# A change to a kernel

A Trainium2 kernel in Tile. Each change is traced through the code before it is run; then its result is given, and at the end why.

## The inputs

From the reference program:

~~~python
D_MODEL = 1024
BATCH = 1
SEQ = 512
DEPTH = 1
HG_HEADS = 8
HG_DK = 128
HG_DV = D_MODEL // HG_HEADS
HG_CHUNK = 32
NSA_HEADS = 8
NSA_GROUPS = 2
NSA_REP = NSA_HEADS // NSA_GROUPS
NSA_DK = 128
NSA_DV = 128
CMP_BLOCK = 32
CMP_STRIDE = 16
CMP_HIDDEN = 128
SLC_BLOCK = 64
SLC_TOPK = 16
WINDOW = 512
Q_BLOCK = 64
FORCE_SCORE = 1e4
REL_BUCKETS = 32
REL_MAX_DIST = 128
N_GROUPS = 4
EXP_PER_GROUP = 8
N_EXPERTS = N_GROUPS * EXP_PER_GROUP
TOPK_IN_GROUP = 2
D_EXPERT = D_MODEL // 2
MOE_BLOCK = 128
ALPHA = (2 * DEPTH) ** 0.25
BETA = (8 * DEPTH) ** -0.25
SPLITS = (HG_HEADS * HG_DK, HG_HEADS * HG_DK, HG_HEADS * HG_DV, HG_HEADS * HG_DV,
          NSA_HEADS * NSA_DK,
          NSA_GROUPS * NSA_DK, NSA_GROUPS * NSA_DV,
          NSA_GROUPS * NSA_DK, NSA_GROUPS * NSA_DV,
          NSA_GROUPS * NSA_DK, NSA_GROUPS * NSA_DV,
          3 * NSA_HEADS, D_MODEL, D_MODEL)
D_IN = sum(SPLITS)
CHUNK = 64
N_MIXERS = 4
N_HEADS = 16
HEAD_DIM = D_MODEL // N_HEADS
def setup_inputs(seed=0):
    out = dict(first_inputs(seed))
    for name, value in second_inputs(seed + 1).items():
        if name != "x":
            out[name + "_2"] = value
    return out
def setup_inputs(seed=0):
    import zlib
    import numpy as np
    out = dict(_drawn_inputs(seed))
    spreads = {}
    factors = {'b_in': 5.6,
     'hg_lb_logits': 4.167,
     'hg_norm_w': 4.765,
     'cmp_pos_k': 8.0,
     'cmp_w1_k': 3.786,
     'cmp_b1_k': 64.0,
     'cmp_w2_k': 4.246,
     'cmp_pos_v': 6.76,
     'cmp_b1_v': 34.875,
     'rel_bias': 3.037,
     'router_grp_b': 22.815,
     'router_exp_b': 16.789}
    for name, (base, spread) in spreads.items():
        noise = np.random.default_rng([zlib.crc32(name.encode()), seed]).standard_normal(out[name].shape)
        drawn = base * np.exp(spread * noise) if base else spread * noise
        out[name] = __import__('jax').numpy.asarray(drawn.astype(out[name].dtype))
    for name, factor in factors.items():
        out[name] = (out[name] * factor).astype(out[name].dtype)
    return out
~~~

## The kernel

This version passes the check below. Parts that the changes do not touch are left out, as marked.

~~~python
import math
from contextlib import ExitStack, contextmanager
import numpy as np
import concourse.bass as bass
import concourse.tile as tile
from concourse import mybir
from concourse.masks import make_identity
F32 = mybir.dt.float32
F32R = mybir.dt.float32r
BF = mybir.dt.bfloat16
I32 = mybir.dt.int32
U8 = mybir.dt.uint8
# ... lines 13 to 15 left out
PSUM = bass.MemoryType.PSUM
# ... lines 17 to 25 left out
    def tile(self, shape, dtype, **kw):
        size = 4 * math.prod(shape[1:])
        n = self.least or (64 if size >= 512 else None)
        return self.pool.tile(shape, dtype, align_bytes=n, **kw)
# ... lines 30 to 33 left out
def consts(g, pool, wpool):
# ... lines 35 to 37 left out
    g.ones = pool.tile([128, 128], F32, name="ones")
    nc.gpsimd.memset(g.ones, 1.0)
# ... lines 40 to 43 left out
    g.ws = WS(g, wpool, 3, 4)
class Parts:
    def __init__(self, tiles, h):
        self.tiles, self.h = tiles, h
    def __getitem__(self, ix):
        return self.tiles[ix[1] // self.h][(ix[0], ix[1] % self.h) + ix[2:]]
class WS:
# ... lines 51 to 58 left out
    def half(self, rv, a, b, pin=None):
# ... lines 60 to 63 left out
        with tc.issue_after(pin[0].ins) if pin else ExitStack():
            self.last_hi = nc.scalar.activation(hi, rv, AF.Copy)
        with tc.issue_after(pin[1].ins) if pin else ExitStack():
            self.last = nc.vector.tensor_tensor(lo, rv, hi.bitcast(F32), op=ALU.subtract)
# ... lines 68 to 74 left out
def mm3(nc, ps, terms):
    n = len(terms)
    for i, (lh, ll, rh, rl) in enumerate(terms):
        nc.tensor.matmul(ps, lh, rh, start=(i == 0), stop=False)
        nc.tensor.matmul(ps, lh, rl, start=False, stop=False)
        last = nc.tensor.matmul(ps, ll, rh, start=False, stop=(i == n - 1))
    return last
# ... lines 82 to 84 left out
        for ps, t in zip(pss, terms):
# ... lines 86 to 89 left out
def split(g, hi, lo, src, tmp=None):
    g.nc.scalar.activation(hi, src, AF.Copy)
# ... lines 92 to 102 left out
def transposed(g, pool, pp, x, dg, sc, sh, hi, lo, ptags):
    nc = g.nc
    for k0 in range(0, 8, len(ptags)):
        ps = [pp.tile([128, 4, 128], F32, name="tps", tag=t, bufs=b) for t, b in ptags[:8 - k0]]
        for i in range(4):
            for k, p in enumerate(ps):
# ... lines 109 to 149 left out
def route_state(g, pool):
    nc = g.nc
    r = g.route = G()
    r.row = pool.tile([128, 2, 4], F32, name="row")
# ... lines 154 to 157 left out
    r.at = pool.tile([128, 32], I32, name="at")
    r.obase = pool.tile([128, 1], F32, name="obase")
    r.pidx = iota(g, pool, [128, 1], [[0, 1]], "pidx", 1)
class Front:
    def __init__(self, g, pool, work, pp, ptags, x1d, cols, mods, w_rg, w_re, b_rg, b_re):
        nc = g.nc
        self.g, self.pool, self.work, self.pp, self.ptags, self.x1d = g, pool, work, pp, ptags, x1d
# ... lines 165 to 194 left out
    def sums(self):
        nc, g = self.g.nc, self.g
        for k in range(8):
            nc.tensor.matmul(self.lps[:, 4:6], g.ones, self.w_r[:, k], start=(k == 0), stop=(k == 7))
        nc.vector.tensor_copy(self.uv[:, 0], self.lps[:, 4])
        nc.vector.tensor_tensor(self.uv[:, 1], self.lps[:, 5], self.b_r, op=ALU.add)
    def logits(self, i, x):
        g, pool, pp = self.g, self.work, self.pp
# ... lines 203 to 221 left out
    def high(self, i, x, n):
# ... lines 223 to 225 left out
        nc.scalar.activation(g.nhi[:, i], n, AF.Copy)
# ... lines 227 to 233 left out
def router(g, f, pp, ptag, pbufs):
# ... lines 235 to 257 left out
    m1, _, oh1 = first_max(ing, 8, "a")
    in2 = rp.tile([128, 4, 8], F32, name="in2")
    nc.vector.scalar_tensor_tensor(in2, oh1, -3e38, ing, op0=ALU.mult, op1=ALU.add)
    m2, _, oh2 = first_max(in2, 8, "b")
    OH = rp.tile([128, 2, 4, 32], F32, name="OH")
    for j, oh in enumerate((oh1, oh2)):
# ... lines 264 to 281 left out
    nc.vector.tensor_tensor_scan(cum, g.ones[:, 0:32], nb, 0.0, op0=ALU.mult, op1=ALU.add)
# ... lines 283 to 292 left out
    nc.vector.tensor_reduce(r.row, OH, axis=AX.X, op=ALU.add)
    def rest(pool):
        x, ok, dx = (rp.tile([128, 1], F32, name=n) for n in ("swx", "swo", "swd"))
        le, at = gt[:, :, 0], gt[:, :, 1]
# ... lines 297 to 301 left out
        nc.vector.tensor_scalar(x, x, -float(SWAP), ok, op0=ALU.add, op1=ALU.mult)
        nc.vector.tensor_scalar(dx, x, -1.0, None, op0=ALU.mult)
        nc.vector.tensor_scalar(x, x, float(SWAP), None, op0=ALU.add)
        nc.vector.tensor_scalar(at, r.iot[:, 0:32], x, None, op0=ALU.is_equal)
        nc.vector.scalar_tensor_tensor(at, r.iot[:, 0:32], float(SWAP), at, op0=ALU.is_equal, op1=ALU.subtract)
# ... lines 307 to 314 left out
        for q, first in enumerate((x64, 64.0 * SWAP)):
            nc.vector.tensor_scalar(ro, r.row, first, None, op0=ALU.subtract)
# ... lines 317 to 319 left out
        nc.vector.scalar_tensor_tensor(r.row, ro, dx, r.row, op0=ALU.mult, op1=ALU.add)
        nc.vector.tensor_scalar(x64, ok, -64.0, 64.0, op0=ALU.mult, op1=ALU.add)
        nc.vector.tensor_scalar(ro, r.row, 2047.5, None, op0=ALU.is_gt)
        nc.vector.scalar_tensor_tensor(r.row, ro, x64, r.row, op0=ALU.mult, op1=ALU.add)
        nc.vector.tensor_copy(r.rowi, r.row)
# ... lines 325 to 347 left out
class Stream:
    def __init__(self, g, w1, w3, w2):
        self.g, self.w, self.raws, self.ring, self.n, self.regs = g, (w1, w3, w2), {}, [], 0, {}
# ... lines 351 to 367 left out
    def fetch(self, e, j, h):
        if (e, j, h) in self.raws:
# ... lines 370 to 372 left out
        sync, ws = self.g.nc.sync, self.g.ws
        kind, n = self.place()
        if kind == "parts":
            t = [ws.pool.tile([128, 1024], F32, tag=x, name=x + "raw", bufs=ws.nhi) for x in ("whi", "wlo")]
            for q in range(2):
                self.last = sync.dma_start(t[q], v[:, 1024 * q:1024 * q + 1024])
        else:
            u = (ws.raw(1, 2048)[:, 0] if kind == "raw" else
                 kind.tile([128, 2048], F32, tag="xraw", name="xraw", bufs=n))
            self.last = sync.dma_start(u, v)
            t = [u[:, 0:1024], u[:, 1024:2048]]
        self.raws[e, j, h] = t
UP = ((0, 0), (1, 0), (0, 1), (1, 1))
def t2_early(g, pool, w1, w3, w2):
    st = g.stream = Stream(g, w1, w3, w2)
    st.add(pool, 5)
    st.add("raw", g.ws.nraw)
# ... lines 390 to 392 left out
def t2_ahead(g):
    st = g.stream
    for n in LATE:
        st.add(g.es2.enter_context(sbuf(g.tc, name="t2late%d" % n, bufs=1, side="right", reuse_waits="tile")), n)
    st.add("parts", g.ws.nhi)
# ... lines 398 to 400 left out
def t2(g, yscr, x1d, g2, ln2g_, ln2b_, ahead):
    nc, tc, ws, r, st = g.nc, g.tc, g.ws, g.route, g.stream
    alloc, raws = st.alloc, st.raws
    es = g.es2
    with es:
        pp = es.enter_context(tc.tile_pool(name="t2p", bufs=1, space=PSUM))
        ee = es.enter_context(ExitStack())
        eg = ee.enter_context(sbuf(tc, name="t2g", bufs=1, side="right"))
        def gather(nblk, base, between=None):
            n = nblk * 64
            rb = eg.tile([128, 2, 4], F32, name="rb", tag="rb", bufs=2)
            if isinstance(base, int):
                nc.vector.tensor_scalar(rb, r.row, float(-base), None, op0=ALU.add)
            else:
                nc.vector.tensor_scalar(rb, r.row, base, None, op0=ALU.subtract)
            oh = eg.tile([128, 4, n], F32R, name="oh", tag="oh%d" % nblk, bufs=1)
            for i in range(4):
                o1 = eg.tile([128, 256], F32, name="o1", tag="o1", bufs=1)[:, :n]
                nc.vector.tensor_scalar(o1, r.iot[:, :n], rb[:, 0, i:i + 1], None, op0=ALU.is_equal)
                last = nc.vector.scalar_tensor_tensor(oh[:, i], r.iot[:, :n], rb[:, 1, i:i + 1], o1,
                                                      op0=ALU.is_equal, op1=ALU.add)
            if between is not None:
                with tc.issue_after(last.ins):
                    between()
            xg = eg.tile([128, 8 * nblk, 64], F32, name="xg", tag="xg%d" % nblk, bufs=2 if nblk > 1 else 1)
            def step(s):
# ... lines 427 to 434 left out
                for k in range(8 // nblk):
                    dst, src = xg[:, 8 * s + k * nblk:8 * s + k * nblk + nblk], ps[:, k * nblk:k * nblk + nblk]
                    sc, sh = (g.cols2[:, q, 8 // nblk * s + k:8 // nblk * s + k + 1] for q in range(2))
                    if k % 2:
                        nc.vector.tensor_scalar(dst, src, sc, sh, op0=ALU.mult, op1=ALU.add)
                    else:
                        nc.scalar.activation(dst, src, AF.Identity, scale=sc, bias=sh)
            return xg.rearrange("p (k b) n -> p k b n", b=nblk), step
        def up(xs, raw, together=True):
            pss = [pp.tile([128, 512], F32, name="A", tag="A", bufs=3) for _ in xs]
# ... lines 445 to 466 left out
        def down(sgs, raw, stores):
            yps = [pp.tile([128, 512], F32, name="yp", tag="yp", bufs=2) for _ in sgs]
# ... lines 469 to 476 left out
            for yp, store in zip(yps, stores):
# ... lines 478 to 481 left out
                else:
                    for nh in range(2):
                        p = slice(64 * nh, 64 * nh + 64)
# ... lines 485 to 498 left out
        def store_at(row):
            if row == 29 * 64:
                return y29.append
            if 1920 <= row < 2048:
                return ylast[row - 1920:row - 1856]
            return lambda y: nc.gpsimd.dma_start(yscr[row:row + 64].rearrange("r (h n) -> h r n", h=2), y)
        xgs, y29 = {}, []
        def raw(e):
            def get(j, h):
                st.fetch(e, j, h)
                return raws.pop((e, j, h))
# ... lines 510 to 522 left out
        def onehot_last():
            rb = eg.tile([128, 2, 4], F32, name="rb", tag="rb", bufs=2)
            nc.vector.tensor_scalar(rb, r.row, -30.0 * 64, None, op0=ALU.add)
            oh = eg.tile([128, 4, 128], F32, name="ohl", tag="oh4", bufs=1)
            for i in range(4):
                o1 = eg.tile([128, 256], F32, name="o1", tag="o1", bufs=1)[:, 0:128]
                for j, t in enumerate((o1, oh[:, i])):
# ... lines 530 to 539 left out
        def late():
            xa, yy, last = [], [], []
            DG = alloc()[:, 0:1024].rearrange("p (i n) -> p i n", n=128)
# ... lines 543 to 545 left out
            def go(f, **kw):
                with tc.issue_after(last[-1].ins) if last else ExitStack():
                    last.append(f(**kw))
            for i in range(4):
# ... lines 550 to 558 left out
                if i == 1:
                    lnt = alloc()
                    for q, v in enumerate((ln2g_, ln2b_)):
                        go(nc.gpsimd.dma_start, out=lnt[:, 1024 * q:1024 * q + 1024], in_=AP(v, 0, [[0, 128], [1, 1024]]))
            return lnt[:, 0:1024], lnt[:, 1024:2048], xa, yy, last[-1], DG
# ... lines 564 to 597 left out
        for e in range(32):
            ts = up(sources(e + 1), raw(e + 1)) if e < 31 else None
            if e == 30:
                for h in range(2):
                    st.fetch(e, 2, h)
                with tc.issue_after(st.last.ins):
                    late_store = nc.sync.dma_start(yscr[1856:1920].rearrange("r (h n) -> h r n", h=2), y29[0])
                with tc.issue_after(late_store.ins):
# ... lines 606 to 610 left out
            if e == 29:
                oht, ylast = onehot_last()
            if e == 30:
                ln2g, ln2b, xa, yys, last, DG = late()
        with tc.issue_after(g.pins[0][0].ins):
            nc.scalar.preload_act_table_set("sqrt_and_others")
        ee.close()
        x2 = Parts([g.x_tile(F32) for _ in range(4)], 1)
        with sbuf(tc, name="t2f", bufs=1) as fp:
            g.dg2 = []
            for i in range(4):
                a = xa[i]
                tot = fp.tile([128, 2], F32, name="tot", tag="tot", bufs=4)
                for nh in range(2):
                    s = slice(512 * nh, 512 * nh + 512)
                    ps = pp.tile([128, 512], F32, name="cps", tag="A", bufs=3)
                    nc.tensor.matmul(ps, oht[:, i], ylast[:, s], start=True, stop=False)
                    for j in range(2):
                        nc.tensor.matmul(ps, DG[:, 2 * i + j], yys[i][:, j, s], start=False, stop=(j == 1))
                    nc.vector.scalar_tensor_tensor(a[:, s], a[:, s], 2.0 ** 0.25, ps, op0=ALU.mult, op1=ALU.add,
                                                   accum_out=tot[:, nh:nh + 1])
                layer_norm(g, fp, a, tot, ln2g, ln2b, x2[:, i], "l2")
                g.dg2.append(rms_diag(g, fp, x2[:, i], i, g.xpool, ("ljunk2", 1)))
                g.pins.append((g.last_sqrt, g.last_dg))
            with tc.issue_after(last.ins):
                ahead()
    return x2
HQ, HF, HI, HGT, NQ = 0, 1024, 2048, 3072, 4096
KC, VC, KS, VS, KW, VW, NG, MGH, MGN = 5120, 5376, 5632, 5888, 6144, 6400, 6656, 6680, 7704
def per_partition(g, cp, lp, pp, lists, name):
    nc = g.nc
    rows = sum(it[3] for it in lists)
    pt = cp.tile([128, rows], F32, name=name)
    t = lp.tile([128, 128], F32, name="ptr" + name)
    out, r = {}, 0
    for eng, src, off, cnt, names in lists:
        eng.dma_start(t[r:r + cnt], AP(src, off, [[128, cnt], [1, 128]]))
        for n, k in names:
            out[n] = pt[:, r:r + k]
            r += k
    ps = pp.tile([128, 512], F32, name="ptp", tag="pj", bufs=3)
    nc.tensor.transpose(ps[:, :rows], t[:rows], g.ident[:rows, :rows])
    nc.scalar.activation(pt, ps[:, :rows], AF.Copy)
    return out
class Ada:
    def __init__(self, g, pool, pp, ptag="pj", pbufs=3):
        self.g, self.pool, self.pp, self.ptag, self.pbufs = g, pool, pp, ptag, pbufs
        self.queue, self.rows, self.raw = [], 2, None
    def act(self, c, name):
        nc = self.g.nc
        t = self.g.cp.tile([128, 8], F32, name=name)
        nc.sync.dma_start(t, c.rearrange("o (p k) -> p (o k)", p=128))
        s = self.g.cp.tile([128, 8], F32, name=name + "s")
        nc.scalar.activation(s, t, AF.Silu)
        return s
    def acc(self, w, s, v, h, rows=None, raw=None):
        nc = self.g.nc
        rows, raw = rows or self.rows, raw or self.raw
        a = self.pool.tile([128, 512], F32, name="acc", tag="acc", bufs=1)
        wv = w.rearrange("(p k) n -> p k n", p=128)
        c0 = v * 1024 + h * 512
        for k0 in range(0, 8, rows):
            r = raw() if raw else self.pool.tile([128, rows, 512], F32, name="araw", tag="araw", bufs=2)
            nc.sync.dma_start(r, wv[:, k0:k0 + rows, c0:c0 + 512])
            for k in range(k0, k0 + rows):
                if k == 0:
                    nc.vector.tensor_scalar(a, r[:, k - k0], s[:, 0:1], None, op0=ALU.mult)
                else:
                    nc.vector.scalar_tensor_tensor(a, r[:, k - k0], s[:, k:k + 1], a, op0=ALU.mult, op1=ALU.add)
                if k % 2 or self.raw:
                    yield
        return a
    def col(self, w, s, v, h, b, dst, gain=None, **kw):
        nc = self.g.nc
        a = yield from self.acc(w, s, v, h, **kw)
        ps = self.pp.tile([128, 512], F32, name="adp", tag=self.ptag, bufs=self.pbufs)
        for j in range(4):
            nc.tensor.matmul(ps[:, j:j + 1], a[:, j * 128:(j + 1) * 128], self.g.ones[:, 0:1], start=True, stop=True)
        nc.vector.tensor_tensor(dst, ps[:, 0:4], b, op=ALU.add)
        if gain is not None:
# ... lines 691 to 712 stand in the diff
        br = self.pool.tile([1, 512], F32, name="br", tag="br", bufs=1)
        nc.gpsimd.dma_start(br, AP(b, v * 1024 + h * 512, [[512, 1], [1, 512]]))
        if mul is not None:
            mr = self.pool.tile([1, 512], F32, name="mr", tag="mr", bufs=1)
            nc.gpsimd.dma_start(mr, mul[0:1, h * 512:h * 512 + 512])
        a = yield from self.acc(w, s, v, h)
        ps = self.pp.tile([128, 512], F32, name="adr", tag=self.ptag, bufs=self.pbufs)
        nc.tensor.matmul(ps[0:1], self.g.ones[:, 0:1], a, start=True, stop=True)
        nc.vector.scalar_tensor_tensor(br, ps[0:1], add, br, op0=ALU.add, op1=ALU.add)
        if mul is not None:
            nc.vector.tensor_tensor(br, br, mr, op=ALU.mult)
        nc.gpsimd.dma_start(dst[0:1, h * 512:h * 512 + 512], br)
        yield
    def pump(self, n=1):
        while n and self.queue:
            try:
                next(self.queue[0])
                n -= 1
            except StopIteration:
                self.queue.pop(0)
def ada_first(ada, d, m, ca):
    q = []
    for n, v, add in (("g1", 2, 1.0), ("sc2", 4, 1.0), ("sh2", 3, 0.0), ("g2", 5, 1.0)):
        q += [ada.row(d.ada_w[0], ca, v, h, d.ada_b[0], getattr(m, n), add) for h in range(2)]
    return q
def ada_second(ada, d, m, vec, ca2, names):
    q = []
    for n in names:
        for h in range(2):
            c = slice(4 * h, 4 * h + 4)
            if n in ("gm", "gf"):
                v, k = {"gm": (2, 1), "gf": (5, 3)}[n]
                q.append(ada.row(d.ada_w_2[0], ca2, v, h, d.ada_b_2[0], getattr(m, n), 0.0, d.norm_g_2[0, k:k + 1]))
            else:
                v, b, gain = {"Am": (1, "scm", "ng0"), "Bm": (0, "shm", None), "Af": (4, "scf", "ng2"),
                              "Bf": (3, "shf", None)}[n]
                q.append(ada.col(d.ada_w_2[0], ca2, v, h, vec[b][:, c], getattr(m, n)[:, c],
                                 gain=vec[gain][:, c] if gain else None))
    return q
def t1(g, d):
    nc, tc = g.nc, g.tc
    top = ExitStack()
    with top:
        pp = top.enter_context(tc.tile_pool(name="t1p", bufs=1, space=PSUM))
        b_in = d.b_in[0]
        eh, ek, ea = (top.enter_context(ExitStack()) for _ in range(3))
        hp = eh.enter_context(sbuf(tc, 256, name="t1h", bufs=1))
        hhi = hp.tile([128, 8, 512], F32R, name="hhi")
        hlo = hp.tile([128, 8, 512], F32R, name="hlo")
        op_ = eh.enter_context(sbuf(tc, name="t1o", bufs=1))
        adp = ea.enter_context(sbuf(tc, name="t1ada", bufs=1, side="right"))
        ada = Ada(g, adp, pp)
        ca, ca2 = ada.act(d.c, "ca"), ada.act(d.c_2, "ca2")
        ex = top.enter_context(ExitStack())
        xp = ex.enter_context(sbuf(tc, name="t1x", bufs=1))
        xs = []
        for i in range(4):
            x = xp.tile([128, 1024], F32, name="x%d" % i)
            nc.sync.dma_start(x, d.x[0, 128 * i:128 * i + 128])
            xs.append(x)
        vec = per_partition(g, g.cp, xp, pp, [
            (nc.sync, d.ada_b[0], 0, 16, (("sh1", 8), ("sc1", 8))),
            (nc.sync, b_in, 0, 52, (("hq", 8), ("hf", 8), ("", 8), ("hg", 8), ("nq", 8), ("kc", 2), ("vc", 2),
                                      ("ks", 2), ("", 2), ("kw", 2), ("", 2))),
            (nc.sync, d.hg_lb_logits[0], 0, 16, (("lb0", 8), ("lb1", 8))),
            (nc.sync, d.hg_norm_w[0], 0, 8, (("nw", 8),)),
            (nc.sync, d.cmp_b1_k[0], 0, 1, (("b1k", 1),)), (nc.sync, d.cmp_b1_v[0], 0, 1, (("b1v", 1),))], "pt1")
        ws = g.ws
# ... lines 781 to 788 stand in the diff
                    raws.append(r)
            if h == 0:
                first = ws.load(8, 256, w_in[:, :, HF:HF + 256])
        m = g.mod
        S1 = xp.tile([128, 8], F32, name="S1")
        H1 = xp.tile([128, 8], F32, name="H1")
        def scaled(h):
            for k in range(4 * h, 4 * h + 4):
                t = xp.tile([128, 512], F32, name="htmp", tag="htmp", bufs=2)
                if k < 4 or k % 2:
                    nc.scalar.activation(t, hf[k], AF.Identity, scale=S1[:, k:k + 1], bias=H1[:, k:k + 1])
                    split(g, hhi[:, k], hlo[:, k], t)
                else:
                    nc.vector.tensor_scalar(t, hf[k], S1[:, k:k + 1], H1[:, k:k + 1], op0=ALU.mult, op1=ALU.add)
                    split(g, hhi[:, k], hlo[:, k], t)
        for i in range(4):
            mv = layer_norm_stats(g, xp, xs[i], "l0")
            nc.scalar.activation(xs[i], xs[i], AF.Identity, scale=mv[:, 1:2], bias=mv[:, 2:3])
        hf = {}
        for k in (4, 5, 6, 7, 0, 1, 2, 3):
            tag, n = ("pj", 3) if k > 3 else (("b0", "hU")[k // 2], 2)
            ps = pp.tile([128, 4, 128], F32, name="tps", tag=tag, bufs=n)
            for i in range(4):
                nc.tensor.transpose(ps[:, i], xs[i][:, k * 128:(k + 1) * 128], g.ident)
            hf[k] = ps.rearrange("p a b -> p (a b)")
            if k > 3:
                t = op_.tile([128, 512], F32, name="xnT", tag="o", bufs=8)
                nc.scalar.activation(t, hf[k], AF.Copy)
# ... lines 817 to 830 stand in the diff
            (nc.gpsimd, d.ada_b_2[0], 0, 48, (("shm", 8), ("scm", 8), ("", 8), ("shf", 8), ("scf", 8), ("", 8))),
            (nc.gpsimd, d.norm_g_2[0, 0], 0, 8, (("ng0", 8),)), (nc.gpsimd, d.norm_g_2[0, 2], 0, 8, (("ng2", 8),))],
            "pt2"))
        oh = xp.tile([33, 1024], F32, name="boh")
        nc.gpsimd.dma_start(oh, d.onehot)
        rel = xp.tile([33, 8], F32, name="rel")
        nc.gpsimd.memset(rel[32:33], 1e30)
        nc.gpsimd.dma_start(rel[0:32], d.rel_bias.rearrange("h b -> b h"))
        nc.vector.tensor_scalar(rel[0:32], rel[0:32], -1.0, None, op0=ALU.mult)
        vb = xp.tile([8, 1024], F32, name="vb")
        for h2 in range(2):
            ps = pp.tile([128, 512], F32, name="vbp", tag="b0", bufs=2)
            nc.tensor.matmul(ps[0:8], rel, oh[:, 512 * h2:512 * h2 + 512], start=True, stop=True)
            nc.scalar.activation(vb[:, 512 * h2:512 * h2 + 512], ps[0:8], AF.Copy)
        nc.gpsimd.dma_start(g.vbias, vb)
        ex.close()
        lb = g.cp.tile([128, 8], F32, name="lb")
        om = g.cp.tile([128, 8], F32, name="om")
        mx = g.cp.tile([128, 3, 8], F32, name="lbt")
        with tc.issue_after(ada.last.ins):
            nc.vector.tensor_tensor(mx[:, 0], vec["lb0"], vec["lb1"], op=ALU.max)
        nc.vector.tensor_tensor(mx[:, 1], vec["lb0"], mx[:, 0], op=ALU.subtract)
        nc.vector.tensor_tensor(mx[:, 2], vec["lb1"], mx[:, 0], op=ALU.subtract)
        nc.scalar.activation(mx[:, 1:3], mx[:, 1:3], AF.Exp)
        nc.vector.tensor_tensor(mx[:, 0], mx[:, 1], mx[:, 2], op=ALU.add)
        nc.vector.reciprocal(mx[:, 0], mx[:, 0])
        nc.vector.tensor_tensor(lb, mx[:, 1], mx[:, 0], op=ALU.mult)
        nc.vector.tensor_scalar(om, lb, -1.0, 1.0, op0=ALU.mult, op1=ALU.add)
        ada.queue = ada_first(ada, d, m, ca) + ada_second(ada, d, m, vec, ca2, ("Am", "Bm"))
        calls = [0]
        def pump():
            calls[0] += 1
            if calls[0] > 8:
                ada.pump(1 + (calls[0] % 3 == 0))
        def feat(whi, wlo, f):
            pump()
            ps = pp.tile([128, 512], F32, tag="pj", name="pj", bufs=3)
            s = slice(f * 128, f * 128 + 128)
            mm3(nc, ps, [(whi[:, k, s], wlo[:, k, s], hhi[:, k], hlo[:, k]) for k in range(8)])
            return ps
        def tok(whi, wlo, i, n, ps):
            if i % 2:
                pump()
            s = slice(i * 128, i * 128 + 128)
            mm3(nc, ps, [(hhi[:, k, s], hlo[:, k, s], whi[:, k], wlo[:, k]) for k in range(8)])
        kp = ek.enter_context(sbuf(tc, 32, name="t1k", bufs=1, side="right"))
        kT, vv, outs = {}, {}, ([], [])
        flag = kp.tile([128, 1], F32, name="flag")
        for nm in ("ks", "kw"):
            kT[nm] = kp.tile([128, 2, 512], F32, name=nm)
        for nm in ("vs", "vw"):
            vv[nm] = kp.tile([128, 4, 256], F32, name=nm)
        gates = kp.tile([128, 4, 24], F32, name="gates")
        kcmp = kp.tile([128, 2, 31], F32, name="kcmp")
        vcmp = kp.tile([31, 2, 128], F32, name="vcmp")
        nc.gpsimd.memset(flag, 1.0)
        nc.gpsimd.affine_select(out=flag, in_=flag, pattern=[[0, 1]], compare_op=ALU.is_ge, fill=0.0, base=-31,
                                channel_multiplier=1)
        bv = kp.tile([128, 2, 280], F32, name="bv")
        nc.gpsimd.dma_start(bv[:, 0, 0:256], AP(b_in, VS, [[0, 128], [1, 256]]))
        nc.gpsimd.dma_start(bv[:, 1], AP(b_in, VW, [[0, 128], [1, 280]]))
        def side_proj(q):
            if q < 2:
                nm, col = (("ks", KS), ("kw", KW))[q]
                w = ws.get(8, 256, w_in[:, :, col:col + 256])
                for f in range(2):
                    nc.scalar.activation(kT[nm][:, f], feat(*w, f), AF.Identity, bias=vec[nm][:, f:f + 1])
            else:
                nm, col = (("vs", VS), ("vw", VW))[q - 2]
                w = ws.get(8, 256, w_in[:, :, col:col + 256])
                for i2 in range(2):
                    ps = pp.tile([128, 2, 256], F32, tag="pj", name="pj", bufs=3)
                    for j in range(2):
                        tok(*w, 2 * i2 + j, 256, ps[:, j])
                    nc.vector.tensor_tensor(vv[nm][:, 2 * i2:2 * i2 + 2], ps,
                                            bv[:, q - 2:q - 1, 0:256].to_broadcast([128, 2, 256]), op=ALU.add)
        with sbuf(tc, 32, name="t1g", bufs=1) as gp:
            mask = gp.tile([128, 128], I32, name="hmask")
            nc.gpsimd.memset(mask, 1)
            nc.gpsimd.affine_select(out=mask, in_=mask, pattern=[[1, 128]], compare_op=ALU.is_ge, fill=0, base=0,
# ... lines 911 to 924 left out
            for pr in range(4):
# ... lines 926 to 928 left out
                if pr:
                    fw = ws.get(8, 256, w_in[:, :, HF + 256 * pr:HF + 256 * pr + 256])
                else:
                    pss = [pp.tile([128, 512], F32, tag="pj", name="pj", bufs=3) for _ in range(2)]
                    mm3_by_k(nc, pss, [[(first[0][:, k, s], first[1][:, k, s], hhi[:, k], hlo[:, k]) for k in range(8)]
                                       for s in (slice(0, 128), slice(128, 256))])
                for f in range(2):
# ... lines 936 to 939 left out
                    nc.scalar.activation(ft[:, 0:512], ps, AF.Sigmoid, bias=vec["hf"][:, h:h + 1])
# ... lines 941 to 970 left out
                qw = ws.get(8, 256, w_in[:, :, HQ + 256 * pr:HQ + 256 * pr + 256])
                qs = []
                for f in range(2):
                    ps = feat(*qw, f)
                    qin = gp.tile([128, 512], F32, name="qin", tag="qin", bufs=2)
                    nc.vector.scalar_tensor_tensor(qin, ps, vec["hq"][:, 2 * pr + f:2 * pr + f + 1], fs[f][0],
# ... lines 977 to 981 left out
                wh, wl = ws.get(8, 256, w_in[:, :, HI + 256 * pr:HI + 256 * pr + 256])
                v = gp.tile([128, 4, 256], F32, name="v", tag="v", bufs=2)
                for i2 in range(2):
                    ps = pp.tile([128, 2, 256], F32, tag="pj", name="pj", bufs=3)
# ... lines 986 to 989 left out
                gw = ws.get(8, 256, w_in[:, :, HGT + 256 * pr:HGT + 256 * pr + 256])
                gs = []
                for f in range(2):
                    ps = feat(*gw, f)
                    sg = gp.tile([128, 512], F32, name="sg", tag="sg", bufs=2)
                    nc.scalar.activation(sg, ps, AF.Sigmoid, bias=vec["hg"][:, 2 * pr + f:2 * pr + f + 1])
                    gs.append(sg)
                side_proj(pr)
                for f in range(2):
# ... lines 999 to 1005 left out
                    nc.scalar.activation(ku, kt, AF.Copy)
# ... lines 1007 to 1019 left out
                    o = pp.tile([128, 4, 128], F32, name="ho", tag="ho", bufs=1)
# ... lines 1021 to 1025 left out
                        S2 = gp.tile([128, 128], F32, name="S", tag="S", bufs=3)
# ... lines 1027 to 1034 left out
                    on = gp.tile([128, 4, 128], F32, name="on", tag="on", bufs=1)
# ... lines 1036 to 1040 left out
                    for tt in range(4):
                        nc.scalar.activation(on[:, tt], o[:, tt], AF.Copy, scale=ss[:, tt:tt + 1])
                        nc.tensor.transpose(oT[:, tt], on[:, tt], g.ident)
                    ob = op_.tile([128, 512], F32, name="o", tag="o", bufs=8)
                    nc.vector.scalar_tensor_tensor(ob, oT.rearrange("p a b -> p (a b)"), vec["nw"][:, h:h + 1], sg,
                                                   op0=ALU.mult, op1=ALU.mult)
                    outs[0].append(ob)
        with sbuf(tc, name="t1c", bufs=1) as cpo:
# ... lines 1049 to 1051 left out
            for nm, col, w1, w2, pos, b1 in cmps:
                kt = cpo.tile([128, 2, 512], F32, name=nm)
                kw_ = ws.get(8, 256, w_in[:, :, col:col + 256])
                for f in range(2):
                    nc.scalar.activation(kt[:, f], feat(*kw_, f), AF.Identity, bias=vec[nm][:, f:f + 1])
# ... lines 1057 to 1068 left out
            wg = ws.load(8, 24, w_in[:, :, NG:NG + 24])
            wgs = cpo.tile([128, 8, 48], F32R, name="wgs")
            nc.scalar.activation(wgs[:, :, 0:24], wg, AF.Copy)
# ... lines 1072 to 1074 left out
            gps = pp.tile([128, 512], F32, tag="pj", name="pj", bufs=3)
# ... lines 1076 to 1080 left out
            nc.scalar.activation(gsb, gps[0:48], AF.Copy)
            ps = pp.tile([128, 4, 24], F32, tag="pj", name="pj", bufs=3)
# ... lines 1083 to 1087 left out
            for br, (nm, col, w1, w2, pos, b1) in enumerate(cmps):
# ... lines 1089 to 1103 left out
                nc.scalar.activation(h1, hps[:, 0:62], AF.Silu, bias=vec[b1])
# ... lines 1105 to 1114 left out
        with sbuf(tc, name="t1q", bufs=1) as qp:
# ... lines 1116 to 1121 left out
            def evac(dst, src):
                ev[0] += 1
                if ev[0] % 2:
                    nc.vector.tensor_copy(dst, src)
                else:
                    nc.scalar.activation(dst, src, AF.Copy)
            for pr in range(4):
                qw = ws.get(8, 256, w_in[:, :, NQ + 256 * pr:NQ + 256 * pr + 256])
                qT = qp.tile([128, 2, 512], F32, name="qT", tag="qT", bufs=2)
                for f in range(2):
                    nc.vector.tensor_scalar(qT[:, f], feat(*qw, f), vec["nq"][:, 2 * pr + f:2 * pr + f + 1],
                                            -(128.0 ** -0.5), op0=ALU.add, op1=ALU.mult)
                for f in range(2):
# ... lines 1135 to 1137 left out
                    with tc.issue_after(nc.gpsimd.dma_start(W, AP(g.vbias, 1024 * h, [[1, 128], [1, 897]])).ins):
# ... lines 1139 to 1162 left out
                    o = pp.tile([128, 512], F32, name="no", tag="ho", bufs=1)
                    nc.tensor.matmul(o, vcmp[:, gg], pct, start=True, stop=False)
                    last = ("kw", 3)
                    for br, (kn, vn) in enumerate((("ks", "vs"), ("kw", "vw"))):
                        for i in range(4):
                            n = 128 * (i + 1)
                            S = pp.tile([128, 512], F32, name="S", tag="hU", bufs=2)
# ... lines 1170 to 1186 left out
                            for j in range(i + 1):
                                nc.tensor.matmul(o[:, 128 * i:128 * i + 128], vv[vn][:, j, 128 * gg:128 * gg + 128],
                                                 PT[:, j], start=False, stop=((kn, i) == last and j == i))
                    ob = np_.tile([128, 512], F32, name="n", tag="n", bufs=8)
                    nc.scalar.activation(ob, o, AF.Copy)
                    outs[1].append(ob)
        ada.pump(-1)
# ... lines 1194 to 1201 left out
        with sbuf(tc, name="t1mm", bufs=1) as tp_:
            ada.pool, ada.rows, ada.raw = tp_, 4, lambda: ws.raw(4, 512)
            ada.queue = ada_second(ada, d, m, vec, ca2, ("gm", "Af", "Bf", "gf"))
            hi2 = tp_.tile([128, 2, 8, 512], F32R, name="hi2")
            lo2 = ([], [])
            for q, (p, tag) in enumerate(((op_, "o"), (np_, "n"))):
# ... lines 1208 to 1215 left out
            for c in range(4):
                ts = []
                for q, (col, nm, wb) in enumerate(((MGH, "mgh", wbh), (MGN, "mgn", wbn))):
                    w = ws.get(8, 256, w_in[:, :, col + 256 * c:col + 256 * c + 256])
                    sgs = []
                    for f in range(2):
                        sg = tp_.tile([128, 512], F32, name="msg", tag="msg%d" % f, bufs=2)
                        nc.scalar.activation(sg, feat(*w, f), AF.Sigmoid,
                                             bias=vec[nm][:, 2 * c + f:2 * c + f + 1])
                        sgs.append(sg)
                    wh, wl = ws.get(8, 256, wb[:, :, 256 * c:256 * c + 256])
                    for f in range(2):
                        ps = pp.tile([128, 512], F32, tag="pj", name="pj", bufs=3)
                        s = slice(f * 128, f * 128 + 128)
                        mm3(nc, ps, [(wh[:, k, s], wl[:, k, s], hi2[:, q, k], lo2[q][k]) for k in range(8)])
                        ada.pump(4)
# ... lines 1232 to 1236 left out
            ada.pump(-1)
        eh.close()
        finish_t1(g, d, pp, mhi, mlo, em)
def finish_t1(g, d, pp, mhi, mlo, em):
    nc, tc, ws, m = g.nc, g.tc, g.ws, g.mod
    g.xpool = g.xo_.enter_context(sbuf(tc, name="x2p", bufs=1))
    g.xt = {F32: [], F32R: []}
    def x_tile(dtype):
        first = dtype == F32R and not g.xt[dtype]
        pool, kw = (early, {}) if first else (g.xpool, {"tag": "xt", "bufs": 4})
# ... lines 1247 to 1249 left out
    x1 = Parts([x_tile(F32) for _ in range(4)], 1)
# ... lines 1251 to 1253 left out
    raw = [ws.load(8, 256, wo[:, :, 256 * c:256 * c + 256]) for c in range(3)]
    w = [ws.split(raw[c], 8, 256) for c in range(2)]
# ... lines 1256 to 1259 left out
    xp = eq.enter_context(sbuf(tc, name="x1q", bufs=1))
    def bcast(src, name):
        t = xp.tile([128, 1024], F32, name=name)
# ... lines 1263 to 1265 left out
    raw.append(ws.load(8, 256, wo[:, :, 768:1024]))
    g.cols2 = early.tile([128, 2, 8], F32, name="cols")
    f = Front(g, xk, xp, pp, ("ho", 1, "b0", 2), g.x1d, g.cols2, (m.sc2, m.sh2),
# ... lines 1269 to 1272 left out
    tot = xp.tile([128, 4, 5], F32, name="tot")
    tot2 = xp.tile([128, 4], F32, name="tot2")
    xss = []
    def product(i, c):
        s, cs, xi = slice(128 * i, 128 * i + 128), slice(256 * c, 256 * c + 256), x1[:, i]
        ps = pp.tile([128, 256], F32, tag="pj", name="pj", bufs=3)
        hi, lo = w[c]
        last = mm3(nc, ps, [(mhi[:, k, s], mlo[:, k, s], hi[:, k], lo[:, k]) for k in range(8)])
        y = ps
        if c < 2:
            y = xp.tile([128, 256], F32, name="yo", tag="yo", bufs=1)
# ... lines 1284 to 1290 left out
        if c == 3:
            xs = xp.tile([128, 1024], F32, name="ax", tag="ax", bufs=2)
            layer_norm(g, xp, xi, t[:, 3:5], l1g, l1b, xs, "l1", tot2[:, i:i + 1])
            xss.append(xs)
        return last
    for c in range(2):
# ... lines 1297 to 1300 left out
        w.append(ws.split(raw[2 + c], 8, 256))
# ... lines 1302 to 1312 left out
    for i, c in ((0, 2), (1, 2), (0, 3), (1, 3), (2, 2), (2, 3), (3, 2), (3, 3)):
        mm = product(i, c)
        if (i, c) == (1, 2):
            with tc.issue_after(mm.ins):
                f.sums()
        for what, q in order.get((i, c), ()):
            what(q)
    for q in (2, 3):
        with tc.issue_after(f.last_sqrt.ins):
# ... lines 1322 to 1327 left out
def qkv_raw(ws, n, v, queue):
    grp, m = n // 3, n % 3
    raw = ws.raw(8, 256)
# ... lines 1331 to 1338 left out
def t3_ahead(g, w_qkv):
    return [qkv_raw(g.ws, n, w_qkv.rearrange("(k p) n -> p k n", p=128), g.nc.gpsimd) for n in range(3)]
def t3(g, x2, raws, w_qkv, w_o, w_in, w_out, out):
    nc, tc, ws, mod = g.nc, g.tc, g.ws, g.mod
    es = ExitStack()
    with es:
        pp = es.enter_context(tc.tile_pool(name="t3p", bufs=1, space=PSUM))
        ptags = (("z", 3), ("z", 3), ("tr", 1), ("pv", 1), ("z", 3), ("pj", 3))
# ... lines 1347 to 1359 left out
        with es2:
# ... lines 1361 to 1370 left out
            with tc.issue_after(g.last_sqrt.ins):
                pre = nc.scalar.preload_act_table_set("natural_log_exp_and_others")
            ks = [ap.tile([128, 4, 512], F32R, name="k%d" % j) for j in range(2)]
            for k in ks:
                for b in range(2):
                    other = slice(64 - 64 * b, 128 - 64 * b)
                    nc.vector.tensor_scalar(k[other, 2 + b], one0[other], 0.0, None, op0=ALU.mult)
            def weights(n):
                p = g.pins
                return (ws.split(raws[n], 8, 256, (p[4], p[4]) if n else (p[2], p[3])) if n < 3 else
                        ws.split(qkv_raw(ws, n, qkv_v, nc.gpsimd if n < 6 else nc.sync), 8, 256))
            def proj_qk(n):
                whi, wlo = weights(n)
                pss = [pp.tile([128, 512], F32, tag="pj", name="pj", bufs=3) for _ in range(2)]
                terms = [[(whi[:, k, s], wlo[:, k, s], hhi[:, k], hlo[:, k]) for k in range(8)]
                         for s in (slice(0, 128), slice(128, 256))]
# ... lines 1387 to 1393 left out
                for b in range(2):
                    own, other = (slice(64 * x, 64 * x + 64) for x in (b, 1 - b))
                    nc.scalar.activation(q[own, b], pss[0][own], AF.Copy, scale=0.125)
                    nc.vector.scalar_tensor_tensor(q[other, b], pss[0][own], 0.125, q[own, b].bitcast(F32),
                                                   op0=ALU.mult, op1=ALU.subtract)
                for b in range(2):
                    own, other = (slice(64 * x, 64 * x + 64) for x in (b, 1 - b))
                    nc.scalar.activation(k[own, b], pss[1][own], AF.Copy)
                    if b:
                        nc.vector.tensor_copy(k[other, b], pss[1][own])
                    else:
                        nc.scalar.activation(k[other, b], pss[1][own], AF.Copy)
                    nc.vector.tensor_tensor(k[own, 2 + b], pss[1][own], k[own, b].bitcast(F32), op=ALU.subtract)
                return q, k
            def proj_v(n):
                whi, wlo = weights(n)
                v = ap.tile([128, 4, 256], F32, name="v", bufs=2)
                for i2 in range(2):
                    ps = pp.tile([128, 2, 256], F32, tag="pj", name="pj", bufs=3)
                    for j in range(2):
                        s = slice((2 * i2 + j) * 128, (2 * i2 + j) * 128 + 128)
                        mm3(nc, ps[:, j], [(hhi[:, k, s], hlo[:, k, s], whi[:, k], wlo[:, k]) for k in range(8)])
                    nc.scalar.activation(v[:, 2 * i2:2 * i2 + 2], ps, AF.Copy)
                return v
            ev = [0]
            def attn(grp, f, q, k, v):
                at = [ap.tile([128, 10, 128], F32, name="aT", tag="aT", bufs=4) for _ in range(2)]
                for i, hs in ((0, (0, 1)), (1, (0, 1)), (2, (0,)), (3, (0,)), (3, (1,)), (2, (1,))):
# ... lines 1422 to 1426 left out
                    s = slice(128 * i, 128 * i + 128)
                    for b, r in enumerate(hs):
# ... lines 1429 to 1439 left out
                    for b in range(nb):
                        c = slice(b * n, b * n + n)
# ... lines 1442 to 1447 left out
                    for b, r in enumerate(hs):
# ... lines 1449 to 1453 left out
                        dst = at[r][:, b0:b0 + i + 1]
                        if ev[0] % 2:
                            nc.vector.tensor_copy(dst, tp[:, 0:i + 1])
                        else:
                            nc.scalar.activation(dst, tp[:, 0:i + 1], AF.Copy)
# ... lines 1459 to 1472 left out
        if True:
            def out_stage(bp, wfetch, terms, nk, gv, rsname, dst_fn):
# ... lines 1475 to 1478 left out
                for nh in range(2):
                    c = slice(nh * 512, nh * 512 + 512)
                    ps = [pp.tile([128, 512], F32, tag=t, name="pj", bufs=b) for t, b in (("pj", 3), ("pj", 3), ("pj", 3), ("z", 3))]
# ... lines 1482 to 1517 left out
            out_stage(bp, lambda k, kn, nh: ws.get(kn, 512, wo_v[:, k:k + kn, nh * 512:nh * 512 + 512]),
                      lambda k, i: (ohi[:, k, 128 * i:128 * i + 128], olo[:, k, 128 * i:128 * i + 128]),
                      8, mod.gm, "rs1", lambda i: dg.append(rms_diag(g, cp, x2[:, i], i)))
            transposed(g, cp, pp, x2, dg, mod.Af, mod.Bf, hhi, hlo, ptags[:5] + (("pj", 3),))
# ... lines 1522 to 1527 left out
            for c in range(11):
                gh, gl = ws.get(8, 256, wi_v[:, :, c * 256:c * 256 + 256])
                uh, ul = ws.get(8, 256, wi_v[:, :, 2816 + c * 256:2816 + c * 256 + 256])
                for f in range(2):
                    s = slice(f * 128, f * 128 + 128)
                    pg, pu = [pp.tile([128, 512], F32, tag=t, name="pj", bufs=b) for t, b in (("pj", 3), ("z", 3))]
# ... lines 1534 to 1548 left out
            out_stage(bp, lambda k, kn, nh: ws.get(kn, 512, wf_v[:, k:k + kn, nh * 512:nh * 512 + 512]),
# ... lines 1550 to 1566 left out
def program(tc, d, out):
# ... lines 1568 to 1570 left out
    with sbuf(tc, 32, name="c", bufs=1) as cp, sbuf(tc, 256, name="w", bufs=1, side="right", reuse_waits="tile") as wp, \
# ... lines 1572 to 1580 left out
        for j, n in enumerate(("g1", "sc2", "sh2", "g2", "gm", "gf")):
# ... lines 1582 to 1585 left out
        raws = []
        x2 = t2(g, g.yscr, g.x1d, m.g2, d.ln2_g[0], d.ln2_b[0],
                lambda: raws.extend(t3_ahead(g, d.sb_w_qkv_2[0])))
        t3(g, x2, raws, d.sb_w_qkv_2[0], d.sb_w_o_2[0], d.ffn_w_in_2[0], d.ffn_w_out_2[0], out[0])
# ... lines 1590 to 1604 left out
~~~

## The check

Each version is built for the chip and then run in the instruction-level simulator with its race detector on. The run must end, and the outputs must be finite and agree with the reference within bounds. A version can fail by a data race, a semaphore race, a deadlock, NaN or inf, wrong values, a read of memory that it has not written, or a refusal by the build. The simulator fills memory that was never written with NaN and refuses most reads of bytes that still belong to an earlier tile. Tile gives a tile its slot at its first write; tiles of one tag take their slots in the order in which the code first writes them, while other ready work may be reordered; a deadlock over slots is found when the kernel is built. The race detector takes semaphore waits and drains, with what follows from them, as order. Queue order serves between TensorE's matmuls and transposes, except in the row-tile case below; on another engine it does not order a compute instruction's write after an earlier compute instruction's read, whatever the distance. It also counts as data races, when nothing orders them, two engines on one PSUM bank and 32-partition quadrant, reads included; two matmuls from different row tiles of one tiling mode into one bank and quadrant; and two Pool instructions in which different Q7 cores both read or both write the same 16 partitions, the cores being counted from each operand's start partition. A wait on an engine's compute instruction covers its earlier compute instructions. Most reads of SBUF or PSUM bytes last written under another tensor's name are refused, padding included.

## Change 1, to the kernel above

~~~diff
--- before.py
+++ after.py
@@ -691,22 +691,22 @@
             nc.vector.scalar_tensor_tensor(dst, dst, 1.0, gain, op0=ALU.add, op1=ALU.mult)
         yield
     def first(self, pool, s, parts):
-        nc = self.g.nc
-        ps = self.pp.tile([128, 512], F32, name="adp", tag="ho", bufs=1)
-        for v, (raws, b, dst, add) in enumerate(parts):
-            a = pool.tile([128, 512], F32, name="sacc", tag="sacc", bufs=2)
-            for k in range(8):
-                r, c = raws[k // 4][:, k % 4], s[:, k:k + 1]
-                if k == 0:
-                    nc.vector.tensor_scalar(a, r, c, None, op0=ALU.mult)
-                else:
-                    nc.vector.scalar_tensor_tensor(a, r, c, a, op0=ALU.mult, op1=ALU.add)
+        nc, ones = self.g.nc, self.g.ones
+        ps = self.pp.tile([128, 512], F32, name="adf", tag="ho", bufs=1)
+        for k in range(8):
+            for v, (raws, b, dst, add) in enumerate(parts):
+                nc.tensor.matmul(ps[64 * v:64 * v + 1], s[:, k:k + 1], raws[k // 4][:, k % 4], start=(k == 0), stop=(k == 7))
+        row = pool.tile([128, 512], F32, name="sacc", tag="sacc", bufs=2)
+        pc = self.pp.tile([128, 512], F32, name="adp", tag="pj", bufs=3)
+        for v in range(2):
+            p = slice(64 * v, 64 * v + 1)
+            nc.scalar.activation(row[p], ps[p], AF.Copy)
             for j in range(4):
-                nc.tensor.matmul(ps[:, 4 * v + j:4 * v + j + 1], a[:, j * 128:(j + 1) * 128], self.g.ones[:, 0:1],
+                nc.tensor.matmul(pc[:, 4 * v + j:4 * v + j + 1], row[p, j * 128:(j + 1) * 128], ones[p, 0:1],
                                  start=True, stop=True)
         def last():
             for v, (raws, b, dst, add) in enumerate(parts):
-                self.last = nc.vector.scalar_tensor_tensor(dst, ps[:, 4 * v:4 * v + 4], add, b, op0=ALU.add, op1=ALU.add)
+                self.last = nc.vector.scalar_tensor_tensor(dst, pc[:, 4 * v:4 * v + 4], add, b, op0=ALU.add, op1=ALU.add)
         return last
     def row(self, w, s, v, h, b, dst, add, mul=None):
         nc = self.g.nc
@@ -781,8 +781,8 @@
         w_in = d.w_in[0].rearrange("(k p) n -> p k n", p=128)
         w_ada, raws = d.ada_w[0].rearrange("(p k) n -> p k n", p=128), []
         for h in range(2):
-            for v in (0, 1):
-                for k in range(2):
+            for k in range(2):
+                for v in (0, 1):
                     r = (ws.raw(4, 512) if len(raws) < 3 else
                          xp.tile([128, 4, 512], F32, name="xraw", tag="xraw", bufs=5))
                     nc.sync.dma_start(r, w_ada[:, 4 * k:4 * k + 4, v * 1024 + h * 512:v * 1024 + h * 512 + 512])
@@ -817,14 +817,12 @@
                 hf[k] = t
         def sums(h):
             c = slice(4 * h, 4 * h + 4)
-            return ada.first(xp, ca, [(raws[4 * h + 2 * v:4 * h + 2 * v + 2], vec[n][:, c], dst[:, c], float(v))
+            return ada.first(xp, ca, [(raws[4 * h + v:4 * h + v + 3:2], vec[n][:, c], dst[:, c], float(v))
                                       for v, (n, dst) in enumerate((("sh1", H1), ("sc1", S1)))])
-        last = [sums(0), sums(1)]
         first = ws.split(first, 8, 256)
-        with tc.issue_after(ws.last.ins):
-            last[0]()
+        sums(0)()
         scaled(0)
-        last[1]()
+        sums(1)()
         scaled(1)
         vec.update(per_partition(g, g.cp, xp, pp, [
             (nc.gpsimd, b_in, MGH, 16, (("mgh", 8), ("mgn", 8))),
~~~

### Trace

1. The diff, hunk by hunk.
   - `first`: the vector multiply-accumulate over `raws` becomes 16 matmuls into `ps` (tag "ho", bufs 1) at partitions 0 and 64. `row` (tag "sacc", [128, 512]) receives two ScalarE copies. `pc` (tag "pj", bufs 3) receives eight one-column matmuls, and `last()` reads `pc` instead of `ps`.
   - Loader loop: the order becomes h, k, v instead of h, v, k. It still gives eight tiles, the first three from `ws.raw` and five from tag "xraw".
   - `sums`: the slice becomes `raws[4 * h + v:4 * h + v + 3:2]`. The calls become split, `sums(0)()`, `scaled(0)`, `sums(1)()`, `scaled(1)`, and the `issue_after(ws.last.ins)` goes.

2. Does the new slice pick the right raw tiles? For h=0 the list is (k0,v0), (k0,v1), (k1,v0), (k1,v1). For v=0 the slice is `0:3:2`, items 0 and 2, which are k halves 0 and 1 of v=0. For v=1 it is `1:4:2`, items 1 and 3. For h=1, v=1 it is `5:8:2`, items 5 and 7. `raws[k // 4][:, k % 4]` at k=5 takes item 1, row 1, which was loaded from `w_ada[:, 4:8]`, so it is k=5. The indices agree.

3. Is the arithmetic the same? `s[:, k:k+1]` is a [128, 1] stationary operand and the raw slice a [128, 512] moving operand, so each matmul gives one row of 512 sums over partitions, accumulated over k. This equals the old column sum. Afterwards `row[p, 128j:128j+128]` is [1, 128] stationary and `ones[p, 0:1]` is [1, 1], so `pc[:, 4v+j]` is [128, 1] holding the row's values by partition. The output is 512 fp32 columns, one bank. Values agree apart from rounding.

4. Do the two interleaved groups in `ps` destroy each other's sums? Order: k=0 v=0 start, k=0 v=1 start, k=1 v=0, and so on. The v=1 start comes after v=0's start and before v=0's k=1 add. The Trainium skill's PSUM page says a first matmul clears bits over the bank and only the quadrants it writes. Partition 0 is quadrant 0 and partition 64 is quadrant 2, so v=0's bits stay set. The matmuls have K=128 and use the whole row range, so only column tiles differ. No fault there.

5. Do the ScalarE copies meet matmuls in the same bank and quadrant? `activation(row[p], ps[p], AF.Copy)` reads quadrant 0, then quadrant 2. Tile orders two engines on one bank of a tensor, and each copy depends on the v group's stop matmul at k=7. `row` is written at partitions 0 and 64 over all 512 columns before those same partitions are read, under its own name. `g.ones` is memset over all 128 partitions at the start. These reads are covered.

6. Are the operands legal? The stationary and moving operands of the small matmuls start at the same partition, 0 or 64, both multiples of 32. The `ps` output starts at 0 or 64 as well. ScalarE may read PSUM. The vector operation in `last` has one PSUM input, `pc`, with `b` in SBUF. Nothing here asks for a refusal.

7. Can the slots lock up? "ho" has one slot. `sums(0)` writes and reads `ps`, which is released after the second copy, before `sums(1)` first writes it. The "pj" tag has three slots; `hf[4..7]` are copied to `xnT`, and `pc` is released after its two vector reads. "sacc" has two slots with one tile per call. `hf[0..3]` hold two slots each of "b0" and "hU" until `scaled(0)`, which waits only on `sums(0)()`. Xraw has five tiles for five slots. The chain moves forward. `ada.last`, used later, is still set inside `last()`.

8. How are the eight matmuls into `pc` ordered? For v=0, p is `slice(0, 1)`: K=1 at partition 0, the row tile beginning at row 0. For v=1, p is `slice(64, 65)`: K=1 at partition 64, the row tile at row 64. Both have 128 output columns, hence the same shape and one tiling mode. Both write `pc[:, ...]`, all 128 partitions of one bank, so they share bank and all four quadrants, at columns 0 to 3 and 4 to 7.

9. Does anything wait between `pc` v=0 j=3 and `pc` v=1 j=0? The v=1 matmul needs `row[64]`, so it waits on the second ScalarE copy. That copy needs `ps` k=7 v=1, which stands before the v=0 `pc` matmuls in the PE stream, and it needs nothing from `pc`. A wait on that copy therefore covers the `ps` matmuls and the first copy, but not the four v=0 `pc` matmuls. Their first wait is on the first copy alone, so the second copy can be complete while they run. No other engine touches `pc` until `last()`, after all eight.

10. Could queue order cover it? MATMULs are issued in order, but row tiles run concurrently in the array. The Trainium skill's PSUM page, on collisions, says different row tiles may not access the same bank at the same time and that software must synchronise them. The check withholds queue order across row tiles too. Tile gives two TensorE instructions queue order only, so it adds no semaphore here. The disjoint columns do not help, as the conflict is per bank and quadrant.

11. Is it met on every schedule? The pairs j=0..3 of v=0 against j=0..3 of v=1 exist in both calls, and neither dependency path supplies an order. The old code used full K=128 for `a` and `ones[:, 0:1]`, so the old column writes all came from one row range. This step newly introduces the pair.

12. Weighing: indices, accumulation, operands, initialisation and slots close by steps 2 to 7. The one open fault is the unordered `pc` writes from row tiles 0 and 64 in one bank and quadrant. A PSUM data race is expected to be reported in the first call of `first`.

Verdict before the run: it fails with a data race (chance of passing: 13 in 100).

### Result

The version failed with a data race.

~~~text
PsumBankConflict: PSUM bank conflict (core 0): PE WRITE(adp_265) and the earlier PE WRITE(adp_265) both use PSUM bank 1, partitions 0-31, and nothing orders them: the earlier instruction is PE instruction #53 and engine PE is only synchronized with PE instructions through #49. PSUM collision: two Tensor Engine matmuls from different row tiles (stationary operands at SBUF partitions 0 and 64, tiling mode 32x128) write the same PSUM bank quadrant (partitions 0-127 and 0-127) without ordering. The PE array runs different row tiles of one tiling mode concurrently; on trn2 this is NRT error 1004 (PSUM_COLLISION) at 4 or more fp32 columns per matmul and silently wrong sums at 1-2 columns.
Prior Instruction I-270 :  PE Matmult out=[dt.float32@adp_265_set+3:[[512, 128], [1, 1]]] in=[dt.float32@ones_68_set:[[128, 1], [1, 1]], dt.float32@sacc_264_set+384:[[512, 1], [1, 128]]] start_tensor_calc=True stop_tensor_calc=True tile_size=(32, 128) tile_position=(0, 0) 
Current Instruction I-272 :  PE Matmult wait:S[Activation_49]>=19 out=[dt.float32@adp_265_set+4:[[512, 128], [1, 1]]] in=[dt.float32@ones_68_set+8192:[[128, 1], [1, 1]], dt.float32@sacc_264_set+32768:[[512, 1], [1, 128]]] start_tensor_calc=True stop_tensor_calc=True tile_size=(32, 128) tile_position=(64, 0) 
~~~

## Trying a fix

Steps 8 to 10 found this fault. In the message, I-270 writes column 3 of `adp_265` from row tile (0, 0) and I-272 writes column 4 from (64, 0), both in bank 1. I-272 waits only for Activation_49 at 19. Each row tile needs its own PSUM tile.

~~~diff
--- before.py
+++ after.py
@@ -698,14 +698,14 @@
                 nc.tensor.matmul(ps[64 * v:64 * v + 1], s[:, k:k + 1], raws[k // 4][:, k % 4], start=(k == 0), stop=(k == 7))
         row = pool.tile([128, 512], F32, name="sacc", tag="sacc", bufs=2)
-        pc = self.pp.tile([128, 512], F32, name="adp", tag="pj", bufs=3)
+        pcs = [self.pp.tile([128, 512], F32, name="adp", tag="pj", bufs=3) for _ in range(2)]
         for v in range(2):
             p = slice(64 * v, 64 * v + 1)
             nc.scalar.activation(row[p], ps[p], AF.Copy)
             for j in range(4):
-                nc.tensor.matmul(pc[:, 4 * v + j:4 * v + j + 1], row[p, j * 128:(j + 1) * 128], ones[p, 0:1],
+                nc.tensor.matmul(pcs[v][:, j:j + 1], row[p, j * 128:(j + 1) * 128], ones[p, 0:1],
                                  start=True, stop=True)
         def last():
             for v, (raws, b, dst, add) in enumerate(parts):
-                self.last = nc.vector.scalar_tensor_tensor(dst, pc[:, 4 * v:4 * v + 4], add, b, op0=ALU.add, op1=ALU.add)
+                self.last = nc.vector.scalar_tensor_tensor(dst, pcs[v][:, 0:4], add, b, op0=ALU.add, op1=ALU.add)
         return last
     def row(self, w, s, v, h, b, dst, add, mul=None):
~~~

Two live tiles occupy different banks, so the row tiles no longer meet. Reuse of a slot waits for its vector read, which follows its matmuls. Each call takes two of the three "pj" slots; in `sums(1)` the fourth tile can reuse one that the first `last()` has released, so no deadlock follows. What remains is a fault hidden by the first, or rounding that alters a routing choice. Chance of passing: 86 in 100.

The patched version passed the check.

The run confirms that no reported fault remains and that the slots do not lock up; the patched version was not run on a chip. The patch cures the fault: the two row tiles write separate banks, with no order added between them and the matmul form of `first` kept. It takes a second "pj" slot per call. The three edits are one repair and were tested together.

## Why change 1 failed

The rule, from the Trainium skill's PSUM page: different row tiles may not use one bank at the same time, and software must order them. Before the change the K=128 operands used one row range, so queue order served. A chip could return wrong sums where two such matmuls overlap: that page gives silently wrong sums at 1-2 columns, and each of these matmuls writes one. The chip was not run.

The trace in hindsight. The trace's forecast was right. Steps 8 to 11 decided it, and they hold.

The patched version keeps the interleaved `ps` groups, the one-slot "ho" tag, the reordered raw tiles and the `sums` calls without `issue_after`, and the check reports no fault in them; that settles nothing about the chip. Neither the hidden second fault nor the altered routing choice that the try's forecast allowed for made the check fail.

To carry over. When a change gives matmuls small-K operands that start at different partitions, list each one's row tile and output bank. Two row tiles of one tiling mode that write one PSUM bank and quadrant need a wait or an explicit drain between them, or separate banks, which two live PSUM tiles have, even at disjoint columns.
